# Gated linear attention layer then differential attention layer with meta tokens

A Trainium2 kernel in Tile, and a series of changes to it. Each change is traced through the code, then its result is given.

The kernel normalises 16 meta tokens and 512 real tokens, runs four gated linear attention heads that add into hT, and then runs eight differential attention heads and a final norm. Most matrix products use F32R high and low parts of their operands, and the projections run as generators that Weaver interleaves with the attention steps through W.fill, W.finish and W.settle. Work that should come a little later, such as turning a value tile into token rows, is queued with W.defer and emitted once enough time has been counted. Tiles come from pools with a fixed number of slots per tag (four "ps" banks in PSUM, five "t" tiles in the first layer), and Tile derives the waits that the data needs from the order in which the code emits reads and writes. A conditional block recomputes the scores exactly when the decay is steep.

## The inputs

The reference program's inputs, by name, type and shape:

~~~text
x: float32 [1, 512, 1024]
meta: float32 [16, 1024]
g_norm: float32 [2, 1024]
gla_w_in: float32 [1, 1024, 6160]
gla_w_gate_up: float32 [1, 16, 1024]
gla_b_gate: float32 [1, 1024]
gla_gnorm: float32 [1, 2048]
gla_w_out: float32 [1, 2048, 1024]
diff_w_in: float32 [1, 1024, 8192]
diff_lam: float32 [1, 4, 128]
diff_gnorm: float32 [1, 256]
diff_w_out: float32 [1, 2048, 1024]
rel_bias: float32 [32, 8]
g_final: float32 [1024]
~~~

## The kernel

This version passes the check below. Parts that the changes do not touch are left out, as marked.

~~~python
import math
from collections import deque
from contextlib import ExitStack
import numpy as np
import concourse.bass as bass
import concourse.tile as tile
from concourse import mybir
from concourse._compat import with_exitstack
F32 = mybir.dt.float32
F32R = mybir.dt.float32r
I32 = mybir.dt.int32
AF = mybir.ActivationFunctionType
ALU = mybir.AluOpType
AX = mybir.AxisListType
PSUM = bass.MemoryType.PSUM
P = 128
D = 1024
NM = 16
M3 = 96
NR = 512
L = NM + NR
DI = 2048
KT = D // P
HT = L // 2
G_HEADS, G_HK, G_HV = 4, 256, 512
D_HEADS = 8
RANK = 16
EPS = 1e-6
LAM_INIT = 0.8 - 0.6 * math.exp(-0.3)
NEG = -1.0e30
TAU = 16.0
DECAY_LIMIT = -60.0 * TAU
NBUCK = 32
TLEN = 656
MASKS = ("diag", 1, 2, 4, 8, 16, 32, 64)
PASSES = [(k, 0, q) for k in range(4) for q in range(2)] + [(k, 1, 0) for k in range(4)]
def shape_constants():
# ... lines 38 to 41 left out
    for s in MASKS[1:]:
        same = (j // (2 * s)) == (i // (2 * s))
        levels.append((same & (j % (2 * s) < s) & (i % (2 * s) >= s)).astype(np.float32))
    short = np.zeros((32, NM + 2), np.float32)
    g = np.arange(32)
    short[:, :NM] = g[:, None] <= np.arange(NM)[None, :]
    short[:, NM] = g < NM
    short[:, NM + 1] = g >= NM
    hot = np.zeros((NBUCK + 1, TLEN), np.float32)
    for t in range(TLEN):
        n = t - (P - 1)
        if n < 0:
            hot[NBUCK, t] = 1.0
        elif n < 16:
            hot[n, t] = 1.0
        else:
            large = 16 + int(math.log(n / 16.0) / math.log(8.0) * 16 + 1e-9)
            hot[min(large, NBUCK - 1), t] = 1.0
    return {"ident": ident, "tri": tri, "levels": np.stack(levels), "hot": hot, "short": short}
class Weaver:
    def __init__(self):
        self.queue, self.late, self.left, self.stop = deque(), [], 0.0, None
    def add(self, gen, us=0.0):
        self.queue.append(gen)
        self.left += us
        return gen
    def following(self):
        return self.queue[1] if len(self.queue) > 1 else None
    def defer(self, us, fn):
        self.late.append([us, fn])
    def spent(self, us):
        for d in self.late:
            d[0] -= us
        while self.late and self.late[0][0] <= 0:
            self.late.pop(0)[1]()
    def fill(self, us):
        while us > 0 and self.queue and self.queue[0] is not self.stop:
            try:
                c = next(self.queue[0])
            except StopIteration:
                self.queue.popleft()
                continue
            us -= c
            self.left -= c
            self.spent(c)
    def finish(self, gen=None):
        while self.queue and self.queue[0] is not self.stop and (gen is None or gen in self.queue):
            self.fill(0.1)
    def settle(self):
        while self.late:
            if self.queue and self.queue[0] is not self.stop:
                self.fill(0.1)
            else:
                self.late.pop(0)[1]()
class Part:
    def __init__(self, kind, fn):
        self.kind, self.fn, self.t, self.made = kind, fn, None, False
class Weights:
    def __init__(self, load, room):
        self.load, self.room = load, dict(room)
        self.jobs, self.fifo, self.held = deque(), deque(), 0
    def want(self, key, parts):
        self.jobs.append([key, None, parts])
        return parts
    def want_in_order(self, key, parts):
        self.fifo.extend(self.want(key, parts))
# ... lines 108 to 125 left out
    def pump(self):
        self.fetch()
        while not self.held and self.make_one():
            pass
    def use(self, p):
        if not p.made:
            self.pump()
        return p.t
    def done(self, p):
        self.room[p.kind] += 1
        self.pump()
    def take(self):
        p = self.fifo.popleft()
        self.use(p)
        return p
@with_exitstack
def trunk(ctx, tc, x, meta, g_norm, gla_w_in, gla_w_gate_up, gla_b_gate, gla_gnorm, gla_w_out,
# ... lines 143 to 151 left out
    cp = ctx.enter_context(tc.tile_pool(name="cp", bufs=1))
    wp = ctx.enter_context(tc.tile_pool(name="wp", bufs=2))
    dp = ctx.enter_context(tc.tile_pool(name="dp", bufs=2, space=bass.MemoryType.DRAM))
    ps_pool = ctx.enter_context(tc.tile_pool(name="ps", bufs=4, space=PSUM))
    pb_pool = ctx.enter_context(tc.tile_pool(name="pb", bufs=1, space=PSUM))
    xp = ctx.enter_context(tc.tile_pool(name="xp", bufs=1))
    kp = ctx.enter_context(tc.tile_pool(name="kp", bufs=1))
    uid = [0]
    def T(p, shape, dt, tag, **kw):
        uid[0] += 1
        return p.tile(shape, dt, tag=tag, name=f"{tag}_{uid[0]}", **kw)
    def pb_tile(tag):
        return T(pb_pool, [P, 512], F32, tag, bufs=2 if tag == "bx" else 1)
    turns = [0]
    def pb_pair():
        turns[0] += 1
        return [pb_tile(tag) for tag in (("bx", "bx") if turns[0] % 2 else ("bv", "by"))]
    def ps_tile():
        return T(ps_pool, [P, 512], F32, "ps")
    def by_halves(t):
        return t.rearrange("p (n c) -> p n c", n=2)
    def h2(t):
        return t.rearrange("p (a b) -> p a b", a=2)
    def urgent(fn):
        def run(*a, **kw):
            with tc.high_priority(offset=100):
                return fn(*a, **kw)
        return run
    def split(hi, lo, src, scale=None):
        if scale is None:
            act.activation(hi, src, AF.Copy)
            dve.tensor_tensor(lo, src, hi.bitcast(F32), op=ALU.subtract)
        else:
            act.activation(hi, src, AF.Copy, scale=scale)
            dve.scalar_tensor_tensor(lo, src, scale, hi.bitcast(F32), op0=ALU.mult, op1=ALU.subtract)
    def load_w(w, r0, nk, c0):
        ncol = 2048 // nk
        t = T(wp, [P, nk, ncol], F32, "raw")
        sp.dma_start(t, w[r0:r0 + nk * P, c0:c0 + ncol].rearrange("(k p) c -> p k c", p=P))
        return t
    def load_blocks(w, c0):
        t = T(wp, [P, 4, 512], F32, "raw")
        for i in range(2):
# ... lines 195 to 197 left out
    def load(key):
        return load_w(*key) if len(key) == 4 else load_blocks(*key)
    def w_pair(shape):
        return [T(wp, shape, F32R, tag) for tag in ("wh", "wl")]
    def split_w(raw, ca):
# ... lines 203 to 206 left out
    W = Weaver()
    ws = Weights(lambda *key: load(key), {"pair": 2, "sum": 1, "a11": 1, "a12": 1, "a22": 1})
    def halves_of(c):
        return [Part("pair", lambda raw, ca=ca: split_w(raw, ca)) for ca in (0, c)]
    def block_pair(src):
        wh, wl = w_pair([P, 2, 512])
        split(wh, wl, src)
        return [[t[:, i, :] for t in (wh, wl)] for i in range(2)]
    def want_unit(w, c0):
        def single(tag, b):
            def fn(raw):
                t = [T(wp, [P, 512], F32R, tag + part, bufs=1) for part in "hl"]
                split(*t, raw[:, b, :])
                return t
            return Part(tag, fn)
        def add(o, a, b):
            dve.tensor_tensor(o, a, b, op=ALU.add)
        def sums(raw):
            t = T(wp, [P, 2, 512], F32, "sum", bufs=1)
            add(t[:, 1, :], raw[:, 2, :], raw[:, 3, :])
            add(t[:, 0, :], t[:, 1, :], raw[:, 0, :])
            add(raw[:, 2, :], raw[:, 2, :], raw[:, 0, :])
            return t
        def outer(raw):
            add(raw[:, 1, :], raw[:, 1, :], su.t[:, 0, :])
            ws.room["sum"] += 1
            return block_pair(raw[:, 1:3, :])
        a11, a12, a22 = single("a11", 0), single("a12", 1), single("a22", 3)
        su = Part("sum", sums)
        s21 = Part("pair", lambda raw: block_pair(su.t))
        s43 = Part("pair", outer)
        ws.want((w, c0), [a11, su, s21, a12, s43, a22])
        return a11, a12, a22, s21, s43
    def want_plain(w, c0):
        return ws.want((w, c0), [Part("pair", lambda raw: block_pair(raw[:, 0::3, :])),
                                 Part("pair", lambda raw: block_pair(raw[:, 1:3, :]))])
    def mm3(ps, a, b, first=True, last=True, **kw):
        pairs = ((a[0], b[0]), (a[0], b[1]), (a[1], b[0]))
        for n, (l, r) in enumerate(pairs):
            pe.matmul(ps, l, r, start=first and n == 0, stop=last and n == 2, **kw)
    def split3(dst, src, lo, scale=None):
        kw = {} if scale is None else {"scale": scale}
        hi = dst[:32].bitcast(F32)
        act.activation(dst[:32], src, AF.Copy, **kw)
        act.activation(dst[96 - lo:128 - lo], src, AF.Copy, **kw)
        if scale is None:
            dve.tensor_tensor(dst[lo:lo + 32], src, hi, op=ALU.subtract)
        else:
            dve.scalar_tensor_tensor(dst[lo:lo + 32], src, scale, hi, op0=ALU.mult, op1=ALU.subtract)
    def project(w, xs, n0, nn, banks, ks=range(KT)):
        (wh, wl), (xh, xl) = w.t, xs
        nk = wh.shape[1]
# ... lines 259 to 265 left out
        if ks[-1] == nk - 1:
            ws.done(w)
    def product(bank, w, x, first=True):
        for i, (k, p, q) in enumerate(PASSES):
            pe.matmul(bank[:, :x[q].shape[2]], w[p][:, k * P:(k + 1) * P], x[q][:, k, :], start=first and i == 0,
# ... lines 271 to 273 left out
    class Unit:
        def __init__(self, u, X, sc, dst, tail):
            self.u, self.X, self.sc, self.dst, self.tail = u, X, sc, dst, tail
            self.n = X["b11"][0].shape[2]
            self.freed = None
            self.bx, self.gen, self.tags = None, self.run(), ("bx", "by")
        def __next__(self):
            return next(self.gen)
        @urgent
        def partial(self):
            t = T(up[0], [P, HT], F32, "u", bufs=3)[:, :self.n]
            act.activation(t, self.bx[:, :self.n], AF.Copy, scale=self.sc)
            return t
        def first(self):
            a11 = self.u[0]
            w = ws.use(a11)
# ... lines 290 to 301 left out
            def add(i, n, bank, t, sign):
                if not out:
                    out.extend(o if isinstance(o, list) else [o[:, :self.n], o[:, self.n:]] for o in self.dst())
                o, bank = out[i][n], bank[:, :self.n]
                if sign < 0:
                    dve.scalar_tensor_tensor(o, bank, -sc, t, op0=ALU.mult, op1=ALU.subtract)
                elif sc == 1.0:
                    dve.tensor_tensor(o, bank, t, op=ALU.add)
                else:
                    dve.scalar_tensor_tensor(o, bank, sc, t, op0=ALU.mult, op1=ALU.add)
# ... lines 312 to 322 left out
            def p5():
                self.bv = pb_tile("bv")
                yield from product(self.bv, ws.use(s21)[1], X["t1"])
            def p6():
                yield from product(self.bx, ws.use(s21)[0], X["t2"], False)
                self.u2 = self.partial()
# ... lines 329 to 360 left out
    def rstd_of(dst, ss, n, np_=P, eps=EPS):
        dve.tensor_scalar(dst, ss, 1.0 / n, eps, op0=ALU.mult, op1=ALU.add)
        pool.tensor_tensor(dst, dst, mhalf[:np_, :dst.shape[1]], op=ALU.pow)
    BLK = [(0, NM)] + [(NM + P * b, P) for b in range(4)]
    class Head:
        pass
    def x_parts(i, pool=xp):
        t = T(pool, [P, 2, 4, HT], F32R, f"x{i}", bufs=1)
        return [t[:, j] for j in range(2)]
    X = {n: x_parts(i) for i, n in enumerate(("b11", "b21", "b22", "t1", "t2", "t4"))}
    b_all = T(kp, [P, KT, L], F32, "keep")
    hp = ctx.enter_context(tc.tile_pool(name="hp", bufs=1))
    gctx = ctx.enter_context(ExitStack())
    hT = T(hp, [P, KT, L], F32, "hT")
    gp = gctx.enter_context(tc.tile_pool(name="gp", bufs=1))
    tp = gctx.enter_context(tc.tile_pool(name="tp", bufs=5))
    up = [gctx.enter_context(tc.tile_pool(name="up", bufs=3))]
    def tmp():
        return T(tp, [P, L], F32, "t")
    ones = cp.tile([P, P], F32, name="ones")
    dve.memset(ones, 1.0)
    one1 = ones[:, 0:1]
    mhalf = cp.tile([P, 8], F32, name="mhalf")
    dve.memset(mhalf, -0.5)
    warm = ps_tile()
    def warm_up(n):
        for _ in range(n):
            pe.matmul(warm[:, :P], ones, ones, start=True, stop=True)
    warm_up(10)
    ident = cp.tile([P, P], F32, name="ident")
    sp.dma_start(ident, c_ident)
    xt = []
    grows = T(gp, [16, P], F32, "vm0")
    z2 = T(gp, [P, 2, D], F32, "z")
    v2 = [T(gp, [P, 2, D], F32, f"v{i}") for i in range(2)]
    for b in range(5):
        t0, n = BLK[b]
        t = T(gp, [P, D], F32, ("qs", "ks")[b - 1]) if b in (1, 2) else {0: z2, 3: v2[0], 4: v2[1]}[b][:, 1, :]
        sp.dma_start(t[:n], meta if b == 0 else x[(b - 1) * P:b * P])
        xt.append(t)
        if b == 2:
# ... lines 402 to 413 left out
    tri = cp.tile([P, P], F32, name="tri")
    sp.dma_start(tri, c_tri)
    short = cp.tile([32, NM + 2], F32, name="short")
    sp.dma_start(short, c_short)
    gn_sb = cp.tile([P, 16], F32, name="gn_sb")
    sp.dma_start(gn_sb, g_gn.rearrange("(k p) -> p k", p=P))
    dg_sb = cp.tile([P, 2], F32, name="dg_sb")
    sp.dma_start(dg_sb, d_gn.rearrange("(k p) -> p k", p=P))
    lv = cp.tile([P, 4], F32, name="lv")
# ... lines 423 to 433 left out
    def squares(b):
        sq = z2[:, 0, :]
        n = BLK[b][1]
        act.activation(sq[:n], xt[b][:n], AF.Square, accum_out=sums0[:n, b:b + 1])
    def factor(b):
        n = BLK[b][1]
        rstd_of(sums0[:n, 5 + b:6 + b], sums0[:n, b:b + 1], D, n)
# ... lines 441 to 451 left out
    def raw_copy(b, i, eng):
# ... lines 453 to 456 left out
        else:
            dve.tensor_copy(o, pt)
    def turned(b, ks):
        for k in ks:
            pe.transpose(pts[k][:, (b - 1) * P:b * P], yt[k // 4][:, b - 1, k % 4 * P:(k % 4 + 1) * P], ident)
# ... lines 462 to 491 left out
    g_sb = cp.tile([P, 2, KT], F32, name="g_sb")
# ... lines 493 to 545 left out
    def q_gla_qk(hd, s):
# ... lines 547 to 557 left out
        for j, (u, sc, sign) in enumerate(((us[0], 1.0 / 16.0, 1.0), (us[1], 1.0, -1.0))):
            def dst(j=j):
                t = T(gp, [P, 2, L], F32, ("qs", "ks")[j])
                setattr(s, ("qs", "ks")[j], t)
                return [t[:, i, :] for i in range(2)]
            if hd:
                @urgent
                def tail(i, j=j, sign=sign):
                    d = getattr(s, ("qs", "ks")[j])[:, i, :]
                    dve.tensor_tensor(d, d, factor_of(i, sign), op=ALU.mult)
                gens.append(W.add(Unit(u, X, sc, dst, tail)))
            else:
                es = []
                @urgent
                def evac(i, banks, j=j, sc=sc, sign=sign, dst=dst, es=es):
                    if i == 0:
                        dst()
                        es.append(factor_of(0, sign))
                        if j:
                            es.append(factor_of(1, sign, T(gp, [P, L], F32, "kd")))
                    elif j == 0:
                        es.append(factor_of(1, sign))
                    o, e = getattr(s, ("qs", "ks")[j])[:, i, :], es[i]
                    for n, bank in enumerate(banks):
                        cs = slice(n * HT, (n + 1) * HT)
                        dve.scalar_tensor_tensor(o[:, cs], bank[:, :HT], sc, e[:, cs],
                                                 op0=ALU.mult, op1=ALU.mult)
                gens.append(W.add(plain_unit(u, evac)))
        return gens
    def to_tokens(vt, blocks, short_cols):
        pt, pm = ps_tile(), ps_tile()[:32, :P]
        pe.transpose(pm, short_cols, ident)
        for b, (t0, n) in enumerate(blocks[1:]):
            pe.transpose(pt[:, b * P:(b + 1) * P], vt[:, t0:t0 + n], ident)
        return pt, pm
    def plain_unit(u, evac):
        (a11, a22), (a12, a21) = [ws.use(h) for h in u]
        for i, (wa, wb) in enumerate(((a11, a12), (a21, a22))):
            banks = pb_pair()
            for j, (w, xs) in enumerate(((wa, (X["b11"], b12)), (wb, (X["b21"], X["b22"])))):
                for n, (k, p, q) in enumerate(PASSES):
                    for bank, x in zip(banks, xs):
                        pe.matmul(bank[:, :HT], w[p][:, k * P:(k + 1) * P], x[q][:, k, :],
                                  start=j == n == 0, stop=j == 1 and n == len(PASSES) - 1)
                    if n % 3 == 2:
                        yield 0.66
            evac(i, banks)
        for h in u:
            ws.done(h)
    def q_gla_v(hd, s):
        us = [want_unit(g_w_in, 2048 + 512 * hd + c) for c in (0, 256)] if hd else v_first
        def turned_back(m, vt):
            def post():
                pt, pm = to_tokens(vt, BLK, vt[:, :32])
                cs = slice(m * P, (m + 1) * P)
                split(s.v[0][:, :, cs], s.v[1][:, :, cs], pt.rearrange("p (b c) -> p b c", b=4))
                split3(s.vm[:, cs], pm, 32, short[:, NM:NM + 1])
            W.defer(1.4, post)
        gens = []
        for h, u in enumerate(us):
            vts = []
            def dst(h=h, vts=vts):
                if h == 0:
                    s.vm = T(gp, [M3, 512], F32R, "vm0")
                    s.v = [T(gp, [P, 4, 512], F32R, f"v{i}") for i in range(2)]
                vts.extend([tmp(), tmp()])
                return vts
            if hd:
                gens.append(W.add(Unit(u, X, 1.0, dst, lambda i, h=h, vts=vts: turned_back(2 * h + i, vts[i]))))
            else:
                def evac(i, banks, h=h, vts=vts, dst=dst):
                    if i == 0:
                        dst()
                    for n, bank in enumerate(banks):
                        act.activation(vts[i][:, n * HT:(n + 1) * HT], bank[:, :HT], AF.Copy)
                    turned_back(2 * h + i, vts[i])
                gens.append(W.add(plain_unit(u, evac)))
        return gens[0]
    def gla_gate(hd, s, m, src):
# ... lines 637 to 639 left out
        dve.scalar_tensor_tensor(s.z[:, m, :], e, 1.0, src, op0=ALU.add, op1=ALU.mult)
    def q_gla_z(hd, s, half, raw=False):
        u = want_unit(g_w_in, 4096 + 512 * hd + 256 * half)
        ds = []
        def dst():
            if half == 0:
                s.z = T(gp, [P, 4, L], F32, "z")
            ds.extend([s.z[:, 2 * half + i, :] for i in range(2)] if raw else [tmp(), tmp()])
            return ds
        def tail(i):
            if not raw:
                gla_gate(hd, s, 2 * half + i, ds[i])
# ... lines 652 to 655 left out
    def q_gla_out(hd, s, sink=None):
        for i in range(2):
            ws.want_in_order((g_w_out, 512 * hd, 4, 512 * i), halves_of(256))
        def gen():
            turns[0] = 0
            for c in range(4):
                h = ws.take()
                for mm in range(2):
                    m = 2 * c + mm
                    banks = pb_pair()
                    for n, (k, q, p) in enumerate(PASSES):
                        for i in range(2):
                            pe.matmul(banks[i][:, :HT], h.t[p][:, k, mm * P:(mm + 1) * P], s.y[q][k][:, i * HT:(i + 1) * HT],
                                      start=n == 0, stop=n == len(PASSES) - 1)
                        if n % 3 == 2:
                            yield 0.68
                    if mm:
                        ws.done(h)
                    for i in range(2):
                        hh = hT[:, m, i * HT:(i + 1) * HT]
                        dve.tensor_tensor(hh, hh, banks[i][:, :HT], op=ALU.add)
                    if sink is not None:
                        sink(m)
        return W.add(gen())
    heads = [Head() for _ in range(G_HEADS)]
    q_gla_v(0, heads[0])
    pgs = pb_pair()
    for k in range(KT):
        for n in range(2):
            for i, x in enumerate((X["b11"], b12) if k < 4 else (X["b21"], X["b22"])):
                pe.matmul(pgs[i][:112, :HT], glr[:, k, :], x[n][:, k % 4, :],
                          start=k == 0 and n == 0, stop=k == KT - 1 and n == 1)
        if k >= 3:
            W.fill(0.6)
    gh = T(gp, [P, L], F32R, "a0")
    for i, pg in enumerate(pgs):
        cs = slice(i * HT, (i + 1) * HT)
        act.activation(gs[0:RANK, cs], pg[0:RANK, :HT], AF.Copy)
        dve.tensor_copy(gs[64:64 + RANK, cs], pg[64:64 + RANK, :HT])
        dve.tensor_copy(gs[96:96 + RANK, cs], pg[96:96 + RANK, :HT])
        act.activation(gh[32:32 + RANK, cs], pg[32:32 + RANK, :HT], AF.Copy)
        dve.tensor_tensor(gs[32:32 + RANK, cs], pg[32:32 + RANK, :HT], gh[32:32 + RANK, cs].bitcast(F32), op=ALU.subtract)
    ordered.close()
    wur = T(gp, [P, D], F32R, "z")
    act.activation(wur, wup, AF.Copy)
    dve.tensor_tensor(wur[64:96], wup[64:96], wur[64:96].bitcast(F32), op=ALU.subtract)
    carry = T(gp, [P, L], F32, "c0")
    dve.memset(carry, 1.0)
    dve.memset(carry[:, NM::P], 0.0)
    for b in (0, 3, 4):
        raw_turn(b)
        raw_copy(b, 0, dve)
        raw_copy(b, 1, act)
    @urgent
    def decay(k):
        e = tmp()
        pus = [ps_tile()[:, :HT] for _ in range(2)]
        for i, pu in enumerate(pus):
            pe.matmul(pu, wur[:, k * P:(k + 1) * P], gs[:, i * HT:(i + 1) * HT], start=True, stop=True)
            act.activation(e[:, i * HT:(i + 1) * HT], pu, AF.Abs)
        act.activation(e, e, AF.Exp, scale=-1.0)
        act.activation(e, e, AF.Ln, bias=one1)
        for i, pu in enumerate(pus):
            ei = e[:, i * HT:(i + 1) * HT]
            dve.scalar_tensor_tensor(ei, pu, 0.0, ei, op0=ALU.min, op1=ALU.subtract)
# ... lines 721 to 743 left out
    lam = cp.tile([P, 1], F32, name="lam")
    dgs = cp.tile([P, 2], F32, name="dgs")
# ... lines 746 to 767 left out
    def steep_scores(hd):
# ... lines 769 to 774 left out
        for i in range(2):
# ... lines 776 to 799 left out
            for lv, half in enumerate(MASKS):
                mk = T(tp, [P, P], F32, "mk", bufs=1)
                sp.dma_start(mk, c_levels[lv])
                for t0, n, nb in ((0, NM, 1), (NM, NR, 4)):
# ... lines 804 to 824 left out
                    dve.tensor_tensor(r[:c, :n].rearrange("p (b c) -> p b c", b=nb),
                                      ps[:c, :n].rearrange("p (b c) -> p b c", b=nb),
                                      mk[:c, :c].unsqueeze(1).to_broadcast([c, nb, c]), op=ALU.mult)
                    dve.tensor_tensor(acc[:c, t0:t0 + n], acc[:c, t0:t0 + n], r[:c, :n], op=ALU.add)
        sp.dma_start(steep_dr[hd][0], acc)
        sp.dma_start(steep_dr[hd][1], kd)
    @urgent
    def gla_scores(hd, s):
        s.a = [T(gp, [P, NR], F32R, f"a{i}") for i in range(2)]
        s.kd = T(gp, [P, 2, 400], F32, "kd")
        for i in range(2):
            dve.tensor_scalar(s.kd[:, i, :NM], s.ks[:, i, :NM], eL[:, 2 * hd + i, 0:1], None, op0=ALU.mult)
            dve.tensor_tensor(s.kd[:, i, NM:].rearrange("p (b c) -> p b c", b=3),
                              s.ks[:, i, NM:400].rearrange("p (b c) -> p b c", b=3),
                              eL[:, 2 * hd + i, 1:4].unsqueeze(2).to_broadcast([P, 3, P]), op=ALU.mult)
        sp.dma_start(s.kd, steep_dr[hd][1], cond=steep > 0, cond_hint=False)
        s.am = T(gp, [M3, NM], F32R, "am")
        pm = ps_tile()[:32, :NM]
        for i in range(2):
            pe.matmul(pm, s.ks[:, i, :32], s.qs[:, i, :NM], start=i == 0, stop=i == 1)
        r = tmp()
        dve.tensor_tensor(r[:32, :NM], pm, short[:, :NM], op=ALU.mult)
        ps = ps_tile()
        for b in range(4):
            cs = slice(NM + b * P, NM + (b + 1) * P)
            for i in range(2):
                pe.matmul(ps[:, b * P:(b + 1) * P], s.ks[:, i, cs], s.qs[:, i, cs], start=i == 0, stop=i == 1)
        dve.tensor_tensor(r[:, NM:].rearrange("p (b c) -> p b c", b=4), ps.rearrange("p (b c) -> p b c", b=4),
                          tri.unsqueeze(1).to_broadcast([P, 4, P]), op=ALU.mult)
        sp.dma_start(r, steep_dr[hd][0], cond=steep > 0, cond_hint=False)
        split3(s.am, r[:32, :NM], 64)
        split(s.a[0], s.a[1], r[:, NM:])
    @urgent
    def gla_cross(hd, s, b):
        t0, n = BLK[b]
        ps, w = ps_tile(), (b - 1) * P
        pm = ps[:32, 384:]
        for j in range(b):
            c0 = BLK[j][0]
            o, kc = (ps[:, (j - 1) * P:j * P], slice(c0, c0 + P)) if j else (pm, slice(0, 32))
            for i in range(2):
                pe.matmul(o, s.kd[:, i, kc], s.qs[:, i, t0:t0 + n], start=i == 0, stop=i == 1)
        if b < 4:
            for i in range(2):
                kd = s.kd[:, i, :t0]
                dve.tensor_scalar(kd, kd, eL[:, 2 * hd + i, b:b + 1], None, op0=ALU.mult)
        cs = slice((b - 1) * P, b * P)
        split3(s.cm[:, cs], pm, 64)
        if b > 1:
            cs = slice(w * (b - 2) // 2, w * b // 2)
            split(s.c[0][:, cs], s.c[1][:, cs], ps[:, :w])
    def gla_ready(hd, s):
        s.cm = T(gp, [M3, 4 * P], F32R, "cm")
        s.c = [T(gp, [P, 6 * P], F32R, f"c{i}") for i in range(2)]
        for b in range(1, 5):
            gla_cross(hd, s, b)
            W.fill(1.5)
    def gla_blocks(hd, s, fill, last):
        s.y = None
        def val(b):
            return [t[:, b - 1, :] for t in s.v]
        @urgent
        def output(b):
            t0, n = BLK[b]
            po = ps_tile()
            if b == 0:
                pe.matmul(po[:NM], s.am, s.vm, start=True, stop=True)
            else:
                mm3(po, [t[:, t0 - NM:t0 - NM + P] for t in s.a], val(b), True, False)
                for j in range(1, b):
                    c0 = ((b - 1) * (b - 2) // 2 + j - 1) * P
                    mm3(po, [t[:, c0:c0 + P] for t in s.c], val(j), False, False)
                pe.matmul(po, s.cm[:, (b - 1) * P:b * P], s.vm, start=False, stop=True)
            on = tmp()[:, :512]
            st = T(tp, [P, 2], F32, "st")
            act.activation(on[:n], po[:n], AF.Square, accum_out=st[:n, 0:1])
            rstd_of(st[:n, 1:2], st[:n, 0:1], G_HV, n)
            act.activation(on[:n], po[:n], AF.Copy, scale=st[:n, 1:2])
            return on
        def take_y():
            if not last:
                y = [T(gp, [P, 4, L], F32R, f"y{i}") for i in range(2)]
                return [[t[:, m, :] for m in range(4)] for t in y], [(0, 4, y[0], y[1])]
            qk = [T(gp, [P, 2, L], F32R, tag) for tag in ("qs", "ks")]
            hi = [qk[m // 2][:, m % 2:m % 2 + 1, :] for m in range(4)]
            lo = [T(gp, [P, 1, L], F32R, "kd"), T(tp, [P, 1, L], F32R, "t"),
                  T(gp, [P, 1, L], F32R, "vm0"), T(wp, [P, 1, L], F32R, "sum", bufs=1)]
            return [[t[:, 0, :] for t in hi], [t[:, 0, :] for t in lo]], [(m, m + 1, hi[m], lo[m]) for m in range(4)]
        @urgent
        def rows(b, on):
            t0, n = BLK[b]
            if b == 0:
                s.y, s.groups = take_y()
            pt = ps_tile()
            for m in range(4):
                pe.transpose(pt[:, m * n:(m + 1) * n], on[:n, m * P:(m + 1) * P], ident[:n, :n])
            y = tmp()[:, :512].rearrange("p (m c) -> p m c", m=4)
            dve.tensor_tensor(y[:, :, :n], pt[:, :4 * n].rearrange("p (m c) -> p m c", m=4),
                              s.z[:, :, t0:t0 + n], op=ALU.mult)
            for m0, m1, hi, lo in s.groups:
                split(hi[:, :, t0:t0 + n], lo[:, :, t0:t0 + n], y[:, m0:m1, :n])
        prev = None
        for b in range(5):
            W.fill(fill[0] if b else 0.6)
            if prev is not None:
                rows(b - 1, prev)
            prev = output(b)
            W.fill(fill[1])
        W.fill(2.0)
        rows(4, prev)
    W.fill(1.0)
    pf = ps_tile()
    pe.matmul(pf[0:1, 0:1], fl[:, 1:2], one1, start=True, stop=True)
    dve.tensor_copy(fi, pf[0:1, 0:1])
    W.fill(1.5)
    steep = nc.values_load(fi[0:1, 0:1], min_val=0, max_val=P)
    with tc.If(steep > 0, label="steep"):
        sp.dma_start(hT_dr, hT)
        for hd in range(G_HEADS):
            steep_scores(hd)
        sp.dma_start(hT, hT_dr)
    W.finish(first[-1])
    token_sums(5)
    W.settle()
    for hd in range(G_HEADS):
        s = heads[hd]
        last = hd == G_HEADS - 1
        if hd:
            if not last:
                q_gla_out(hd - 1, heads[hd - 1])
            for half in range(2):
# ... lines 956 to 963 left out
        gla_scores(hd, s)
        W.fill(5.0)
        gla_ready(hd, s)
        if hd == 0:
            hot = T(gp, [P, TLEN], F32, "kd")
            sp.dma_start(hot[:NBUCK + 1], c_hot)
        W.finish()
        W.settle()
        if hd == 0:
            for m in range(4):
                gla_gate(0, s, m, h2(s.z[:, m, :]))
        if hd == 0:
            q_gla_qk(1, heads[1])
        W.stop = None
        if last:
            q_gla_out(hd - 1, heads[hd - 1])
        else:
            W.stop = q_gla_v(hd + 1, heads[hd + 1])
        gla_blocks(hd, s, (1.2, 1.2) if last else (1.7, 1.5), last)
        W.finish()
        W.stop = None
    homes = [T(gp, [P, n, L], F32R, tag) for tag, n in (("y0", 4), ("y1", 4), ("v0", 3), ("v1", 3), ("c0", 1), ("c1", 1))]
    xs2 = [t[:, k, :] for t in homes for k in range(t.shape[1])]
    xs2 = [xs2[:KT], xs2[KT:]]
    hacc = T(kp, [P, 4, D], F32, "keep")
    sums = T(kp, [P, 5], F32, "sums")
    dve.memset(sums, 1.0)
    bd = Head()
    @urgent
    def squares2(m):
        sq = tmp()
# ... lines 995 to 999 left out
    def boundary(m):
        urgent(split)(xs2[0][m], xs2[1][m], hT[:, m, :], scale=g_sb[:, 1, m:m + 1])
        if m >= 4:
            squares2(m)
        def post():
            if m == 0:
                bd.pm = ps_tile()
            pt = ps_tile()
            for b in range(4):
                pe.transpose(pt[:, b * P:(b + 1) * P], hT[:, m, NM + b * P:NM + (b + 1) * P], ident)
            if m < 4:
                pe.transpose(bd.pm[:NM, m * P:(m + 1) * P], hT[:, m, :NM], ident)
            act.activation(hacc[:, :, m * P:(m + 1) * P], pt.rearrange("p (b c) -> p b c", b=4), AF.Copy)
            if m == 3:
                for b in range(5):
                    n = BLK[b][1]
                    t = hacc[:, b - 1, :512] if b else bd.pm[:NM, :]
                    act.activation(tmp()[:n, :512], t, AF.Square, accum_out=sums[:n, b:b + 1])
# ... lines 1018 to 1047 left out
    def halved(t):
        return t.rearrange("p k (n c) -> p k n c", n=2)
    def tokens_and_meta(t):
        return (slice(8, HT), halved(t[:, :, NM:])), (slice(0, 8), halved(t[:, :, :NM]))
# ... lines 1052 to 1058 left out
    def want_diff(c):
        ws.want_in_order((d_w_in, 0, KT, c), halves_of(P))
# ... lines 1061 to 1085 left out
    ep = ctx.enter_context(tc.tile_pool(name="ep", bufs=2))
    up[0] = ep
    B = bd.B
    X = {f"b{i + 1}{n + 1}": [t[:, :, n * HT:(n + 1) * HT] for t in B[i]] for i in range(2) for n in range(2)}
    xs2 = [[B[k // 4][j][:, k % 4, :] for k in range(KT)] for j in range(2)]
    real2 = [[by_halves(t)[:, :, 8:] for t in xs] for xs in xs2]
    def real(X):
        return {n: [t[:, :, 8:] for t in x] for n, x in X.items()}
    def token_sums2(n):
        def blocks():
            return zip(*[tokens_and_meta(hT[:, 4 * i:4 * i + 4, :]) for i in range(2)])
        def sums(name, scale=None):
# ... lines 1098 to 1100 left out
        def add(o, a, b, op):
            for (_, h1), (_, h2) in blocks():
                dve.tensor_tensor(*[(h1, h2)[i][:, :, j] for i, j in (o, a, b)], op=op)
# ... lines 1104 to 1129 left out
    RBLK = [(NR, NM)] + [(NR - P * (j + 1), P) for j in range(4)]
    HBLK = [(None, NM)] + [(t0 + (NM if t0 >= 256 else 0), P) for t0, _ in RBLK[1:]]
    @urgent
    def gate(s, m, zt):
        if s.z is None:
            s.z = T(ep, [P, 2, NR], F32, "z")
        act.activation(s.z[:, m, :], zt, AF.Tanh, scale=0.5)
        act.activation(zt, zt, AF.Copy, scale=dgs[:, m:m + 1])
        dve.scalar_tensor_tensor(s.z[:, m, :], s.z[:, m, :], 1.0, zt, op0=ALU.add, op1=ALU.mult)
    def tok_tile():
        return T(ep, [P, 2 * (256 + NM)], F32, "t", bufs=3)
    def backwards(t):
        return [by_halves(t)[:, 1 - n, HT - 1::-1] for n in range(2)]
    def v_tiles(s):
        s.v = [T(ep, [P, 4, 256], F32R, f"v{i}") for i in range(2)]
        s.vm = T(ep, [M3, 256], F32R, "vm")
    def turned_back2(s, m, vt, first=False):
        if not first:
            urgent(dve.tensor_copy)(vt[:, HT:HT + 8], vt[:, 2 * HT:2 * HT + 8])
        @urgent
        def post():
            end = L if first else 272
            pt, pm = to_tokens(vt, RBLK if first else HBLK, vt[:, end - 32:end])
            cs = slice(m * P, (m + 1) * P)
            split3(s.vm[:, cs], pm, 32, short[:, NM + 1:NM + 2])
            split(s.v[0][:, :, cs], s.v[1][:, :, cs], pt.rearrange("p (b c) -> p b c", b=4))
        W.defer(2.2 if s is not heads[-1] else 1.4, post)
    def q_diff_z(hd, s):
        zts = []
        def dst():
            zts.extend([tok_tile()[:, :NR], tok_tile()[:, :NR]])
            return zts
        return W.add(Unit(want_unit(d_w_in, 3 * DI + 256 * hd), Xr, 1.0, dst, lambda i: gate(s, i, zts[i])), 8.9)
    def q_diff_v(hd, s):
        vts = []
        def dst():
            v_tiles(s)
            vts.extend([tok_tile(), tok_tile()])
            return [backwards(vt) for vt in vts]
        return W.add(Unit(want_unit(d_w_in, 2 * DI + 256 * hd), X, 1.0, dst, lambda i: turned_back2(s, i, vts[i])), 9.2)
    def q_diff_k(hd, s):
        kts = []
        def dst():
            assert not hd or heads[hd - 1].scored
            s.k = [T(ep, [P, 2, L], F32R, f"k{i}", bufs=1) for i in range(2)]
            kts.extend([tok_tile(), tok_tile()])
            return [backwards(kt) for kt in kts]
# ... lines 1177 to 1204 left out
    def diff_steps(hd, s, ys):
        @urgent
        def scores(b):
# ... lines 1208 to 1213 left out
            for m in range(2):
                p = T(ep, [P, L], F32, "p", bufs=3)
                for c0, c1 in ([(0, nk)] if nk <= 512 else [(0, HT), (HT, L)]):
                    ps = ps_tile()
                    mm3(ps[:, :c1 - c0], [s.q[j][:, m, r.ta:r.ta + P] for j in range(2)],
                        [s.k[j][:, m, ko + c0:ko + c1] for j in range(2)])
                    dve.tensor_tensor_reduce(p[:, c0:c1], ps[:, :c1 - c0], s.T[:, c0:c1], op0=ALU.add, op1=ALU.min, scale=1.0,
                                             scalar=st[:, m:m + 1] if c0 else 1.0e38, accum_out=st[:, m:m + 1])
                act.activation(p[:, :nk], p[:, :nk], AF.Exp, scale=-1.0, bias=st[:, m:m + 1], accum_out=st[:, 2 + m:3 + m])
                r.p.append(p[:, :nk])
            dve.reciprocal(st[:, 5:6], st[:, 3:4])
            dve.scalar_tensor_tensor(st[:, 5:6], st[:, 5:6], lam, st[:, 2:3], op0=ALU.mult, op1=ALU.mult)
            dve.scalar_tensor_tensor(r.p[0], r.p[1], st[:, 5:6], r.p[0], op0=ALU.mult, op1=ALU.subtract)
            return r
        @urgent
        def turn(r):
            b, a = r.b, r.p[0]
            pt, pm = ps_tile(), ps_tile()
            for j in range(b + 1):
                pe.transpose(pt[:, j * P:(j + 1) * P], a[:, j * P:(j + 1) * P], ident)
            pe.transpose(pm[:32, :P], a[:, r.nk - 32:r.nk], ident)
            r.am = T(ep, [M3, P], F32R, "am")
            r.aT = [T(ep, [P, 512], F32R, f"aT{i}") for i in range(2)]
            w = (b + 1) * P
            split(r.aT[0][:, :w], r.aT[1][:, :w], pt[:, :w])
            split3(r.am, pm[:32, :P], 64)
        @urgent
        def values(r):
            b = r.b
            ps = ps_tile()
            po = ps[:, :256]
            for j in range(b + 1):
                mm3(po, [r.aT[i][:, j * P:(j + 1) * P] for i in range(2)],
                    [s.v[i][:, b - j, :] for i in range(2)], j == 0, False)
            pe.matmul(po, r.am, s.vm, start=False, stop=True)
            r.on = T(ep, [P, 257], F32, "on")
            ms = r.st[:, 6:7]
            act.activation(ps[:, 256:257], r.st[:, 2:3], AF.Copy, scale=16.0 * math.sqrt(EPS))
            act.activation(r.on, ps[:, :257], AF.Square, scale=1.0 / 16, accum_out=ms)
            r.on = r.on[:, :256]
            pool.tensor_tensor(ms, ms, mhalf[:, :1], op=ALU.pow)
            act.activation(r.on, po, AF.Copy, scale=ms)
        @urgent
        def rows(r):
            pt = ps_tile()
            for m in range(2):
                pe.transpose(pt[:, m * P:(m + 1) * P], r.on[:, m * P:(m + 1) * P], ident)
            y = T(ep, [P, 2, P], F32, "yt")
            cs = slice(r.ta, r.ta + P)
            dve.tensor_tensor(y, pt[:, :256].rearrange("p (m c) -> p m c", m=2), s.z[:, :, cs], op=ALU.mult)
            split(ys[hd][0][:, :, cs], ys[hd][1][:, :, cs], y)
        R = {}
        def A(b):
            R[b] = scores(b)
# ... lines 1268 to 1307 left out
        def finish(i, cs):
            hc = hacc[:, b, cs]
            dve.tensor_tensor(hc, hc, ps[i], op=ALU.add)
            act.activation(o[:, cs], hc, AF.Square, accum_out=st[:, i:i + 1])
# ... lines 1312 to 1348 left out
    for hd in range(D_HEADS):
# ... lines 1350 to 1369 left out
        if hd == D_HEADS - 2:
            ws.room["none"] = 0
            wt = want_last(hd)
            def freed():
                ws.room["none"] += 2
                ws.pump()
            gates[-1].freed = freed
        (A, B, C, E), o = diff_steps(hd, s, ys), (3, 2, 1, 0)
        steps = [(A, 0), (A, 1), (B, 0), (A, 2), (C, 0), (B, 1), (E, 0), (A, 3), (C, 1), (B, 2), (E, 1), (C, 2), (B, 3),
                 (E, 2), (C, 3), (E, 3)]
        steps = [(f, o[i]) for f, i in steps]
        share = {A: 1.5, B: 1.1, C: 1.1, E: 0.5}
        if last:
            steps = steps[:6]
        W.fill(3.0)
        for n, (f, b) in enumerate(steps):
            if last and n == 4:
                if values[hd] in W.queue:
                    W.finish(values[hd])
                W.settle()
                W.fill(2.0)
            if n == 5 and gates[hd] in W.queue:
                W.finish(gates[hd])
            if last and n == 5:
                gfin = T(xp, [P, D], F32, "x0", bufs=1)
                sp.dma_start(gfin, g_final.partition_broadcast(P))
            if n == 5:
                if out2 in W.queue:
                    W.finish(out2)
                ys.append([yt[:, hd % 2, i] for i in range(2)])
            f(b)
            if f is A and b == 0:
                s.scored, W.stop = True, None
                if not last:
                    heads[hd + 1].T = bias_tile(hd + 1)
            W.fill(max((W.left - keep) * share[f] / sum(share[g] for g, _ in steps[n:]),
                       (4.0 if hd % 2 == 0 else 3.0) if n == len(steps) - 2 else 2.4 if f is C else 0.0))
    W.finish()
    W.settle()
# ... lines 1409 to 1432 left out
_INS = ["x", "meta", "g_norm", "gla_w_in", "gla_w_gate_up", "gla_b_gate", "gla_gnorm", "gla_w_out",
        "diff_w_in", "diff_lam", "diff_gnorm", "diff_w_out", "rel_bias", "g_final"]
def build(shapes):
    import concourse.bacc as bacc
    nc = bacc.Bacc("TRN2", target_bir_lowering=False, num_devices=1, dynamic_dma_scratch_size=512)
    args = [nc.dram_tensor(f"in_{n}_dram", shp, F32, kind="ExternalInput").ap() for n, shp in shapes]
    args.append(nc.dram_tensor("out_0_dram", (1, NR, D), F32, kind="ExternalOutput").ap())
# ... lines 1440 to 1442 left out
def arrays_of(inputs):
    arrays = {n: np.ascontiguousarray(inputs[n]) for n in _INS}
    arrays.update(shape_constants())
    return arrays
# ... lines 1447 to 1453 left out
~~~

## The check

Each version is built for the chip and then run in the instruction-level simulator with its race detector on. The run must end, and the outputs must be finite and agree with the reference within bounds. A version can fail by a data race (a PSUM bank conflict among them), a semaphore race, a deadlock, NaN or inf, wrong values, a read of memory that it has not written, or a refusal by the build. The simulator fills memory that was never written with NaN and refuses most reads of bytes that still belong to an earlier tile. Tile gives a tile its slot at its first write; tiles of one tag take their slots in the order in which the code first writes them, while other ready work may be reordered; a deadlock over slots is found when the kernel is built.

## Change 1, to the kernel above

~~~diff
--- before.py
+++ after.py
@@ -839,9 +839,10 @@
                               eL[:, 2 * hd + i, 1:4].unsqueeze(2).to_broadcast([P, 3, P]), op=ALU.mult)
         sp.dma_start(s.kd, steep_dr[hd][1], cond=steep > 0, cond_hint=False)
         s.am = T(gp, [M3, NM], F32R, "am")
-        pm = ps_tile()[:32, :NM]
+        pm = ps_tile()[:, :NM]
         for i in range(2):
-            pe.matmul(pm, s.ks[:, i, :32], s.qs[:, i, :NM], start=i == 0, stop=i == 1)
+            pe.matmul(pm, s.ks[:, i, :P], s.qs[:, i, :NM], start=i == 0, stop=i == 1)
+        pm = pm[:32]
         r = tmp()
         dve.tensor_tensor(r[:32, :NM], pm, short[:, :NM], op=ALU.mult)
         ps = ps_tile()
@@ -861,7 +862,8 @@
         pm = ps[:32, 384:]
         for j in range(b):
             c0 = BLK[j][0]
-            o, kc = (ps[:, (j - 1) * P:j * P], slice(c0, c0 + P)) if j else (pm, slice(0, 32))
+            o = ps[:, (j - 1) * P:j * P] if j else ps[:, 384:]
+            kc = slice(c0, c0 + P)
             for i in range(2):
                 pe.matmul(o, s.kd[:, i, kc], s.qs[:, i, t0:t0 + n], start=i == 0, stop=i == 1)
         if b < 4:
~~~

The meta-token score products in gla_scores and gla_cross now take 128 stationary columns instead of 32, writing all 128 partitions of their PSUM region, of which 32 rows are still read. Two things are to be checked: whether columns 0:128 of s.ks and s.kd are written before these matmuls read them, and whether the wider write to ps[:, 384:] leaves the other column groups of ps intact.

s.ks is a [P, 2, L] tile with L = 528. For head 0 evac writes both slices of HT = 264 columns; for later heads Unit's add writes `o[:, :self.n]` and `o[:, self.n:]`. gla_scores already reads `s.ks[:, i, :NM]` and `s.ks[:, i, NM:400]` to fill s.kd, where tensor_scalar writes columns 0:16 and tensor_tensor 16:400. Both come before the products in emission order, and Tile turns that order into waits. Columns 0:128 of both tiles are therefore written when read.

In gla_cross, ps is one bank of 512 fp32 columns. j = 0 writes 384:512, and j = 1 to 3 write inside 0:384. Each group runs i = 0 and i = 1 back to back, so none is open when the next one starts. The Trainium skill's PSUM page says that a starting matmul clears written bits over the bank in the quadrants it writes, and leaves data alone. Finished columns keep their sums. Stationary column r lands on partition r, so `ps[:32, 384:]` and `pm[:32]` hold the same products as with 32 columns.

Verdict: it passes the check.

Result: the version passed the check.

## Change 2, on top of change 1

~~~diff
--- before.py
+++ after.py
@@ -586,9 +586,9 @@
         return gens
     def to_tokens(vt, blocks, short_cols):
         pt, pm = ps_tile(), ps_tile()[:32, :P]
-        pe.transpose(pm, short_cols, ident)
         for b, (t0, n) in enumerate(blocks[1:]):
             pe.transpose(pt[:, b * P:(b + 1) * P], vt[:, t0:t0 + n], ident)
+        pe.transpose(pm, short_cols, ident)
         return pt, pm
     def plain_unit(u, evac):
         (a11, a22), (a12, a21) = [ws.use(h) for h in u]
@@ -612,7 +612,7 @@
                 cs = slice(m * P, (m + 1) * P)
                 split(s.v[0][:, :, cs], s.v[1][:, :, cs], pt.rearrange("p (b c) -> p b c", b=4))
                 split3(s.vm[:, cs], pm, 32, short[:, NM:NM + 1])
-            W.defer(1.4, post)
+            W.defer(2.4, post)
         gens = []
         for h, u in enumerate(us):
             vts = []
@@ -862,8 +862,7 @@
         pm = ps[:32, 384:]
         for j in range(b):
             c0 = BLK[j][0]
-            o = ps[:, (j - 1) * P:j * P] if j else ps[:, 384:]
-            kc = slice(c0, c0 + P)
+            o, kc = (ps[:, (j - 1) * P:j * P], slice(c0, c0 + P)) if j else (pm, slice(0, 32))
             for i in range(2):
                 pe.matmul(o, s.kd[:, i, kc], s.qs[:, i, t0:t0 + n], start=i == 0, stop=i == 1)
         if b < 4:
@@ -981,7 +980,7 @@
             q_gla_out(hd - 1, heads[hd - 1])
         else:
             W.stop = q_gla_v(hd + 1, heads[hd + 1])
-        gla_blocks(hd, s, (1.2, 1.2) if last else (1.7, 1.5), last)
+        gla_blocks(hd, s, (1.2, 1.2) if last else (1.9, 1.6), last)
         W.finish()
         W.stop = None
     homes = [T(gp, [P, n, L], F32R, tag) for tag, n in (("y0", 4), ("y1", 4), ("v0", 3), ("v1", 3), ("c0", 1), ("c1", 1))]
~~~

The change moves the short transpose last in to_tokens, lengthens the deferral in q_gla_v to 2.4, restores the 32-column meta product in gla_cross, and raises two fill amounts. Two things are to be checked: whether the five "t" slots still suffice while each vt waits for its later post, and whether every post has written s.v and s.vm before gla_blocks reads them.

A vt takes its "t" slot at its first write and holds it until post's transposes. In head 0 plain_unit yields 0.66 eight times per i, and a deferral of 2.4 ends after four yields, so each vt is released before the next is written. In later heads dst makes two vts per Unit, four in all, and the z units and r in gla_scores draw on the same five slots. If a writer does find all five taken, it only waits: post needs two ps tiles and no "t" tile. A waiting r holds pm and ps, two of four ps slots, so post still runs and frees a slot. No circle forms.

Before gla_blocks the loop calls `W.finish()`, which runs out any of this head's value units still queued, and `W.settle()`, which then pops and runs every entry of late. Every post of the head is thus emitted before output reads s.v and s.vm. The next head's value units sit behind W.stop, where fill halts, so the larger fill amounts never reach their vt writes or posts. In to_tokens, pt and pm are separate tiles, so either may be written first.

Verdict: it passes the check.

Result: the version passed the check.

## Change 3, to the kernel above

~~~diff
--- before.py
+++ after.py
@@ -9,6 +9,7 @@
 F32 = mybir.dt.float32
 F32R = mybir.dt.float32r
 I32 = mybir.dt.int32
+U16 = mybir.dt.uint16
 AF = mybir.ActivationFunctionType
 ALU = mybir.AluOpType
 AX = mybir.AxisListType
@@ -61,6 +62,7 @@
 class Weaver:
     def __init__(self):
         self.queue, self.late, self.left, self.stop = deque(), [], 0.0, None
+        self.away = []
     def add(self, gen, us=0.0):
         self.queue.append(gen)
         self.left += us
@@ -69,9 +71,14 @@
         return self.queue[1] if len(self.queue) > 1 else None
     def defer(self, us, fn):
         self.late.append([us, fn])
+    def land(self):
+        while self.away:
+            self.away.pop(0)[1]()
     def spent(self, us):
-        for d in self.late:
+        for d in self.late + self.away:
             d[0] -= us
+        while self.away and self.away[0][0] <= 0:
+            self.away.pop(0)[1]()
         while self.late and self.late[0][0] <= 0:
             self.late.pop(0)[1]()
     def fill(self, us):
@@ -377,6 +384,29 @@
     up = [gctx.enter_context(tc.tile_pool(name="up", bufs=3))]
     def tmp():
         return T(tp, [P, L], F32, "t")
+    def words(t):
+        return t.bitcast(U16)
+    def turn_away(s, m, reals, meta, mask, room, raw, back, us):
+        planes, mpl, lands = room
+        vd = T(dp, [P, 2, 512], U16, "vd")
+        vdm = T(dp, [P, 2, P], U16, "vdm")
+        @urgent
+        def leave():
+            act.activation(planes.rearrange("p h (n c) -> p h n c", n=reals.shape[1]),
+                           words(reals).rearrange("p n (c h) -> p h n c", h=2), AF.Copy)
+            act.activation(mpl, words(meta).rearrange("p (c h) -> p h c", h=2), AF.Copy)
+            sp.dma_start(vd, planes)
+            sp.dma_start(vdm[:, :, :32], mpl)
+        leave()
+        wr = words(raw)
+        sp.dma_start(wr[:, ::-1] if back else wr, vd.rearrange("p h c -> (p h) c"), transpose=True)
+        sp.dma_start(words(lands).unsqueeze(1), vdm.rearrange("p h c -> (p h) c"), transpose=True)
+        @urgent
+        def home():
+            cs = slice(m * P, (m + 1) * P)
+            split3(s.vm[:, cs], lands[:32], 32, mask)
+            split(s.v[0][:, :, cs], s.v[1][:, :, cs], raw)
+        W.away.append([us, home])
     ones = cp.tile([P, P], F32, name="ones")
     dve.memset(ones, 1.0)
     one1 = ones[:, 0:1]
@@ -584,12 +614,6 @@
                                                  op0=ALU.mult, op1=ALU.mult)
                 gens.append(W.add(plain_unit(u, evac)))
         return gens
-    def to_tokens(vt, blocks, short_cols):
-        pt, pm = ps_tile(), ps_tile()[:32, :P]
-        pe.transpose(pm, short_cols, ident)
-        for b, (t0, n) in enumerate(blocks[1:]):
-            pe.transpose(pt[:, b * P:(b + 1) * P], vt[:, t0:t0 + n], ident)
-        return pt, pm
     def plain_unit(u, evac):
         (a11, a22), (a12, a21) = [ws.use(h) for h in u]
         for i, (wa, wb) in enumerate(((a11, a12), (a21, a22))):
@@ -607,12 +631,12 @@
     def q_gla_v(hd, s):
         us = [want_unit(g_w_in, 2048 + 512 * hd + c) for c in (0, 256)] if hd else v_first
         def turned_back(m, vt):
-            def post():
-                pt, pm = to_tokens(vt, BLK, vt[:, :32])
-                cs = slice(m * P, (m + 1) * P)
-                split(s.v[0][:, :, cs], s.v[1][:, :, cs], pt.rearrange("p (b c) -> p b c", b=4))
-                split3(s.vm[:, cs], pm, 32, short[:, NM:NM + 1])
-            W.defer(1.4, post)
+            r0 = m % 2 + (0 if hd else 4)
+            small = b_all[:, r0 + 2, :]
+            room = (words(b_all[:, r0, :NR]).rearrange("p (h c) -> p h c", h=2),
+                    words(small[:, P:P + 32]).rearrange("p (h c) -> p h c", h=2), small[:, :P])
+            turn_away(s, m, vt[:, NM:].unsqueeze(1), vt[:, :32], short[:, NM:NM + 1], room,
+                      vt[:, :NR].rearrange("p (b c) -> p b c", b=4), False, 9.0)
         gens = []
         for h, u in enumerate(us):
             vts = []
@@ -979,6 +1003,7 @@
             q_gla_out(hd - 1, heads[hd - 1])
         else:
             W.stop = q_gla_v(hd + 1, heads[hd + 1])
+        W.land()
         gla_blocks(hd, s, (1.2, 1.2) if last else (1.7, 1.5), last)
         W.finish()
         W.stop = None
@@ -1146,14 +1171,10 @@
     def turned_back2(s, m, vt, first=False):
         if not first:
             urgent(dve.tensor_copy)(vt[:, HT:HT + 8], vt[:, 2 * HT:2 * HT + 8])
-        @urgent
-        def post():
-            end = L if first else 272
-            pt, pm = to_tokens(vt, RBLK if first else HBLK, vt[:, end - 32:end])
-            cs = slice(m * P, (m + 1) * P)
-            split3(s.vm[:, cs], pm, 32, short[:, NM + 1:NM + 2])
-            split(s.v[0][:, :, cs], s.v[1][:, :, cs], pt.rearrange("p (b c) -> p b c", b=4))
-        W.defer(2.2 if s is not heads[-1] else 1.4, post)
+        end = L if first else 272
+        room = (T(ep, [P, 2, NR], U16, "planes"), T(ep, [P, 2, 32], U16, "mpl"), T(ep, [P, P], F32, "lands", bufs=1))
+        turn_away(s, m, vt[:, :NR].unsqueeze(1) if first else by_halves(vt)[:, :, :256], vt[:, end - 32:end],
+                  short[:, NM + 1:NM + 2], room, vt[:, :NR].rearrange("p (b c) -> p b c", b=4), True, 9.0)
     def q_diff_z(hd, s):
         zts = []
         def dst():
@@ -1233,7 +1254,7 @@
                 pe.transpose(pt[:, j * P:(j + 1) * P], a[:, j * P:(j + 1) * P], ident)
             pe.transpose(pm[:32, :P], a[:, r.nk - 32:r.nk], ident)
             r.am = T(ep, [M3, P], F32R, "am")
-            r.aT = [T(ep, [P, 512], F32R, f"aT{i}") for i in range(2)]
+            r.aT = [T(ep, [P, 512], F32R, f"aT{i}", bufs=1) for i in range(2)]
             w = (b + 1) * P
             split(r.aT[0][:, :w], r.aT[1][:, :w], pt[:, :w])
             split3(r.am, pm[:32, :P], 64)
@@ -1387,7 +1408,10 @@
                 if values[hd] in W.queue:
                     W.finish(values[hd])
                 W.settle()
+                W.land()
                 W.fill(2.0)
+            if n == 4:
+                W.land()
             if n == 5 and gates[hd] in W.queue:
                 W.finish(gates[hd])
             if last and n == 5:
~~~

Value transposes move from the tensor engine to DMA transposes through DRAM tiles vd and vdm, with scratch borrowed from b_all and the splits delayed through W.away. Two things are to be checked: whether the b_all rows lent to turn_away have no other live use from leave until home, and whether every element of vdm that the transposing DMA reads has been written.

In turned_back, r0 is `m % 2 + (0 if hd else 4)`. planes is row r0, while lands and mpl are columns 0:128 and 128:160 of row r0 + 2. In head 0, m = 0 borrows rows 4 and 6, m = 1 rows 5 and 7, and m = 2 returns to 4 and 6. plain_unit yields 0.66 eight times per i, so 10.56 µs are counted between the leaves of m = 0 and m = 2, and home is due after 9.0. Head 0's borrowers do not overlap one another, and the first of them already meets the second place.

vdm is a new DRAM tile of [P, 2, P] words. Its only write is `sp.dma_start(vdm[:, :, :32], mpl)`, 64 of 256 words per partition. The transposing DMA reads `vdm.rearrange("p h c -> (p h) c")`, all 256 rows of 128 columns. It is ordered after that write, yet columns 32:128 of every row, 24,576 of 32,768 words, were never written. Column c lands on partition c of lands and home reads only `lands[:32]`, so the unwritten words would not reach s.vm; the simulator refuses the read.

Verdict: it reads memory that it has not written, or goes out of bounds.

Result: the version read memory that it had not written, or went out of bounds.

~~~text
RuntimeError: Attempt to read data for DRAM tensor vdm_64_457 accessed memory that's partially uninitialized
~~~

## Change 4, to the kernel above

~~~diff
--- before.py
+++ after.py
@@ -9,6 +9,7 @@
 F32 = mybir.dt.float32
 F32R = mybir.dt.float32r
 I32 = mybir.dt.int32
+U16 = mybir.dt.uint16
 AF = mybir.ActivationFunctionType
 ALU = mybir.AluOpType
 AX = mybir.AxisListType
@@ -61,6 +62,7 @@
 class Weaver:
     def __init__(self):
         self.queue, self.late, self.left, self.stop = deque(), [], 0.0, None
+        self.away = []
     def add(self, gen, us=0.0):
         self.queue.append(gen)
         self.left += us
@@ -69,9 +71,14 @@
         return self.queue[1] if len(self.queue) > 1 else None
     def defer(self, us, fn):
         self.late.append([us, fn])
+    def land(self):
+        while self.away:
+            self.away.pop(0)[1]()
     def spent(self, us):
-        for d in self.late:
+        for d in self.late + self.away:
             d[0] -= us
+        while self.away and self.away[0][0] <= 0:
+            self.away.pop(0)[1]()
         while self.late and self.late[0][0] <= 0:
             self.late.pop(0)[1]()
     def fill(self, us):
@@ -377,6 +384,29 @@
     up = [gctx.enter_context(tc.tile_pool(name="up", bufs=3))]
     def tmp():
         return T(tp, [P, L], F32, "t")
+    def words(t):
+        return t.bitcast(U16)
+    def turn_away(s, m, reals, meta, mask, room, raw, back, us):
+        planes, mpl, lands = room
+        vd = T(dp, [P, 2, 512], U16, "vd")
+        vdm = T(dp, [P, 2, P], U16, "vdm")
+        @urgent
+        def leave():
+            act.activation(planes.rearrange("p h (n c) -> p h n c", n=reals.shape[1]),
+                           words(reals).rearrange("p n (c h) -> p h n c", h=2), AF.Copy)
+            act.activation(mpl, words(meta).rearrange("p (c h) -> p h c", h=2), AF.Copy)
+            sp.dma_start(vd, planes)
+            sp.dma_start(vdm[:, :, :32], mpl)
+        leave()
+        wr = words(raw)
+        sp.dma_start(wr[:, ::-1] if back else wr, vd.rearrange("p h c -> (p h) c"), transpose=True)
+        sp.dma_start(words(lands).unsqueeze(1), vdm.rearrange("p h c -> (p h) c"), transpose=True)
+        @urgent
+        def home():
+            cs = slice(m * P, (m + 1) * P)
+            split3(s.vm[:, cs], lands[:32], 32, mask)
+            split(s.v[0][:, :, cs], s.v[1][:, :, cs], raw)
+        W.away.append([us, home])
     ones = cp.tile([P, P], F32, name="ones")
     dve.memset(ones, 1.0)
     one1 = ones[:, 0:1]
@@ -586,9 +616,9 @@
         return gens
     def to_tokens(vt, blocks, short_cols):
         pt, pm = ps_tile(), ps_tile()[:32, :P]
-        pe.transpose(pm, short_cols, ident)
         for b, (t0, n) in enumerate(blocks[1:]):
             pe.transpose(pt[:, b * P:(b + 1) * P], vt[:, t0:t0 + n], ident)
+        pe.transpose(pm, short_cols, ident)
         return pt, pm
     def plain_unit(u, evac):
         (a11, a22), (a12, a21) = [ws.use(h) for h in u]
@@ -612,7 +642,7 @@
                 cs = slice(m * P, (m + 1) * P)
                 split(s.v[0][:, :, cs], s.v[1][:, :, cs], pt.rearrange("p (b c) -> p b c", b=4))
                 split3(s.vm[:, cs], pm, 32, short[:, NM:NM + 1])
-            W.defer(1.4, post)
+            W.defer(2.4, post)
         gens = []
         for h, u in enumerate(us):
             vts = []
@@ -979,6 +1009,7 @@
             q_gla_out(hd - 1, heads[hd - 1])
         else:
             W.stop = q_gla_v(hd + 1, heads[hd + 1])
+        W.land()
         gla_blocks(hd, s, (1.2, 1.2) if last else (1.7, 1.5), last)
         W.finish()
         W.stop = None
@@ -1146,14 +1177,10 @@
     def turned_back2(s, m, vt, first=False):
         if not first:
             urgent(dve.tensor_copy)(vt[:, HT:HT + 8], vt[:, 2 * HT:2 * HT + 8])
-        @urgent
-        def post():
-            end = L if first else 272
-            pt, pm = to_tokens(vt, RBLK if first else HBLK, vt[:, end - 32:end])
-            cs = slice(m * P, (m + 1) * P)
-            split3(s.vm[:, cs], pm, 32, short[:, NM + 1:NM + 2])
-            split(s.v[0][:, :, cs], s.v[1][:, :, cs], pt.rearrange("p (b c) -> p b c", b=4))
-        W.defer(2.2 if s is not heads[-1] else 1.4, post)
+        end = L if first else 272
+        room = (T(ep, [P, 2, NR], U16, "planes"), T(ep, [P, 2, 32], U16, "mpl"), T(ep, [P, P], F32, "lands", bufs=1))
+        turn_away(s, m, vt[:, :NR].unsqueeze(1) if first else by_halves(vt)[:, :, :256], vt[:, end - 32:end],
+                  short[:, NM + 1:NM + 2], room, vt[:, :NR].rearrange("p (b c) -> p b c", b=4), True, 9.0)
     def q_diff_z(hd, s):
         zts = []
         def dst():
@@ -1233,7 +1260,7 @@
                 pe.transpose(pt[:, j * P:(j + 1) * P], a[:, j * P:(j + 1) * P], ident)
             pe.transpose(pm[:32, :P], a[:, r.nk - 32:r.nk], ident)
             r.am = T(ep, [M3, P], F32R, "am")
-            r.aT = [T(ep, [P, 512], F32R, f"aT{i}") for i in range(2)]
+            r.aT = [T(ep, [P, 512], F32R, f"aT{i}", bufs=1) for i in range(2)]
             w = (b + 1) * P
             split(r.aT[0][:, :w], r.aT[1][:, :w], pt[:, :w])
             split3(r.am, pm[:32, :P], 64)
@@ -1387,7 +1414,10 @@
                 if values[hd] in W.queue:
                     W.finish(values[hd])
                 W.settle()
+                W.land()
                 W.fill(2.0)
+            if n == 4:
+                W.land()
             if n == 5 and gates[hd] in W.queue:
                 W.finish(gates[hd])
             if last and n == 5:
~~~

The differential heads' value transposes become DMA transposes through vd and vdm with splits delayed in W.away, aT drops to one buffer, and to_tokens and its GLA deferral are retimed. Two things are to be checked: whether home is emitted before values reads s.v and s.vm, with enough slots meanwhile, and whether every element of vdm that the transposing DMA reads has been written.

The stages of diff_steps are scores, turn, values and rows, called A, B, C and E. steps[4] is listed as `(C, 0)`, the first C, and `if n == 4:` calls `W.land()` before `f(b)`, which emits every home in W.away. lands has one slot, so the transposing write for m = 1 waits for m = 0's home, and that home needs only its own lands, raw, s.v and s.vm and the constant mask. One aT buffer suffices, since B stands at steps 2, 5, 9, 12 and C at 4, 8, 11, 14, strictly alternating. The first place raises no circle.

For vdm, turned_back2 passes 32 columns, `vt[:, end - 32:end]`, and leave copies them into mpl, [P, 2, 32]. `sp.dma_start(vdm[:, :, :32], mpl)` then fills columns 0:32 of a [P, 2, P] DRAM tile that this call has just made. The next DMA on vdm transposes `vdm.rearrange("p h c -> (p h) c")`, 256 rows of 128 columns. In every row 96 columns have no writer, and waiting for the mpl store does not supply them. Those columns would land on lands[32:], which home never reads, so they would not reach s.vm, but the simulator's rule is broken at the first value tile turned this way.

Verdict: it reads memory that it has not written, or goes out of bounds.

Result: the version read memory that it had not written, or went out of bounds.

~~~text
RuntimeError: Attempt to read data for DRAM tensor vdm_1548_8805 accessed memory that's partially uninitialized
~~~
